# A change to a kernel

A Trainium2 kernel in raw Bass. Each change is traced through the code before it is run; then its result is given, and at the end why.

## The inputs

From the reference program:

~~~python
D_MODEL = 1024
BATCH = 1
SEQ = 1024
DEPTH = 1
GLA_HEADS = 4
GLA_DV = D_MODEL // GLA_HEADS
GLA_DK = GLA_DV // 2
GLA_RANK = 16
GLA_TAU = 16.0
GLA_CHUNK = 64
SWA_HD = 64
SWA_HEADS = D_MODEL // SWA_HD
SWA_KV_HEADS = 2
SWA_WINDOW = 128
ROPE_DIM = SWA_HD // 4
ROPE_THETA = 500000.0
D_FF = 2816
CONV_W = 3
N_BRANCH = 2
LN_EPS = 1e-5
RMS_EPS = 1e-6
ALPHA = (2.0 * DEPTH) ** 0.25
BETA = (8.0 * DEPTH) ** -0.25
N_MOD = 6
SPLITS = (
    GLA_HEADS * GLA_DK,
    GLA_HEADS * GLA_DK,
    GLA_HEADS * GLA_DV,
    GLA_HEADS * GLA_DV,
    GLA_RANK,
    SWA_HEADS * SWA_HD,
    SWA_KV_HEADS * SWA_HD,
    SWA_KV_HEADS * SWA_HD,
    N_BRANCH * D_MODEL,
)
D_IN = sum(SPLITS)
SPLIT_POINTS = tuple(int(v) for v in np.cumsum(SPLITS)[:-1])
_first_inputs = first_inputs
_narrow_inputs = first_inputs
DEPTH_2 = 2
GRID_W = 64
CTX_LEN = 256
N_EVEN = (DEPTH_2 + 1) // 2
N_ODD = DEPTH_2 // 2
NORM_EPS = 1e-6
ROPE_BASE = 10000.0
RET_HEADS = 8
RET_HD = 64
RWKV_HEADS = 8
def setup_inputs(seed=0):
    out = dict(first_inputs(seed))
    for name, value in second_inputs(seed + 1).items():
        if name != "x":
            out[name + "_2"] = value
    return out
def setup_inputs(seed=0):
    import zlib
    import numpy as np
    out = dict(_drawn_inputs(seed))
    spreads = {}
    factors = {}
    for name, (base, spread) in spreads.items():
        noise = np.random.default_rng([zlib.crc32(name.encode()), seed]).standard_normal(out[name].shape)
        drawn = base * np.exp(spread * noise) if base else spread * noise
        out[name] = __import__('jax').numpy.asarray(drawn.astype(out[name].dtype))
    for name, factor in factors.items():
        out[name] = (out[name] * factor).astype(out[name].dtype)
    return out
~~~

## The kernel

This version passes the check below. Parts that the changes do not touch are left out, as marked.

~~~python
import math
from collections import namedtuple
from contextlib import ExitStack, contextmanager
import numpy as np
import concourse.bass as bass
from concourse import mybir
F32 = mybir.dt.float32
I32 = mybir.dt.int32
U32 = mybir.dt.uint32
F32R = mybir.dt.float32r
ALU = mybir.AluOpType
ACT = mybir.ActivationFunctionType
AX_X = mybir.AxisListType.X
P = 128
D = 1024
KC = D // P
SEQ = 1024
NT = SEQ // P
CTX = 256
NTC = CTX // P
ALL = CTX + SEQ
NTA = ALL // P
# ... lines 23 to 25 left out
DMA = 16
# ... lines 27 to 30 left out
        def sb(label, shape, dt=F32):
            return mem.enter_context(nc.sbuf_tensor(f"{name}_{label}", shape, dt))
        def ps(label, shape=(P, 512), dt=F32):
# ... lines 34 to 38 left out
def rows(start, n=P):
    return bass.ds(start, n)
# ... lines 41 to 68 left out
            def _(act):
                act.wait_ge(s.c_in, DMA * M)
                act.activation(c_act[:], c_raw[:], ACT.Silu).then_inc(s.silu, 1)
# ... lines 72 to 98 left out
        def _(act):
            for k in range(kc):
                act.activation(hi[:, k, :], hT[:, k, :], ACT.Copy).then_inc(s.hi_done, 1)
        @block.vector
        def _(dve):
            for k in range(kc):
                dve.wait_ge(s.hi_done, k + 1)
                dve.tensor_tensor(lo[:, k, :], hT[:, k, :], hi[:, k, :], ALU.subtract)
            dve.drain()
# ... lines 108 to 127 left out
        def strips(eng, body, behind=None):
# ... lines 129 to 149 left out
        def _(sp):
            def load(st, par, col, wd):
                if not isinstance(st, int) or st >= 2:
                    if split:
                        sp.wait_ge(s.lo_done, st - 1)
                    else:
                        sp.wait_ge(s.mm, (st - 1) * ntiles)
                sp.dma_start(w_buf[:, par, :, :wd], w_v[:, :, bass.ds(col, wd)]).then_inc((s.w_even, s.w_odd)[par], DMA)
            strips(sp, load)
# ... lines 159 to 190 left out
        def _(act):
            act.sem_inc(s.act_free, nb // 2)
            def split_hi(st, par, col, wd):
                if split:
                    act.wait_ge((s.w_even, s.w_odd)[par], (st - par) * (DMA // 2) + DMA)
                    if not isinstance(st, int) or st >= 2:
                        act.wait_ge(s.mm, (st - 1) * ntiles)
                    act.activation(w_hi[:, par, :, :wd], w_buf[:, par, :, :wd], ACT.Copy).then_inc(s.hi_done, 1)
            strips(act, split_hi, evacuate(act, 0, s.act_free))
        @block.vector
        def _(dve):
            dve.sem_inc(s.dve_free, nb // 2)
            def split_lo(st, par, col, wd):
                if split:
                    dve.wait_ge(s.hi_done, st + 1)
                    dve.tensor_tensor(w_lo[:, par, :, :wd], w_buf[:, par, :, :wd], w_hi[:, par, :, :wd], ALU.subtract).then_inc(s.lo_done, 1)
            strips(dve, split_lo, evacuate(dve, 1, s.dve_free))
        @block.gpsimd
        def _(pool):
            def store(st, par, col, wd):
                pool.wait_ge(s.act_free, (st + 1) * half + nb // 2)
                pool.wait_ge(s.dve_free, (st + 1) * half + nb // 2)
                pool.dma_start(o_v[:, :, bass.ds(col, wd)], o_buf[:, par, :, :wd]).then_inc(
                    s.out_even if par == 0 else s.out_odd, DMA)
            strips(pool, store)
            pool.wait_ge(s.out_even, DMA * ((total + 1) // 2))
            pool.wait_ge(s.out_odd, DMA * (total // 2))
# ... lines 218 to 239 left out
    def load(eng, c):
        if c < chunks:
            col, wd = strips[c // KC]
            if c >= RAW:
                eng.wait_ge(s.g_lo, c - RAW + 1)
            eng.dma_start(raw[:, c % RAW, :wd], w_v[:, c % KC, col:col + wd]).then_inc(raw_in[c % RAW], DMA)
# ... lines 246 to 285 left out
    def store(eng, u):
        wd = strips[plan[u].strip][1]
        eng.wait_ge((s.g_act, s.g_dve)[u % 2], u // 2 + 1)
        eng.dma_start(plan[u].out, o[:, u % OUT, :wd]).then_inc(stored[u % OUT], DMA)
    def landed(eng, u):
        eng.wait_ge(stored[u % OUT], (u // OUT + 1) * DMA)
    def all_landed(eng, upto=units):
# ... lines 293 to 296 left out
def norm_stage(nc, name, ident, src, row0, ntiles, hT, tok0, norm=None, scale=None, shift=None, weight=None,
               res=None, gate=None, alpha=1.0, affine=None, keep=None, final=None, res_row0=0):
# ... lines 299 to 344 left out
        def _(sp):
            with sp.Fori(0, ntiles // 2) as i:
                for par in range(2):
                    sp.wait_ge(s.x_free, 2 * i + par + 1)
                    if res is not None:
                        sp.dma_start(r[:, par], res[bass.ds(i * (2 * P) + (res_row0 + par * P), P), :]).then_inc((s.r_even, s.r_odd)[par], DMA)
                    if keeps and final is None:
                        sp.wait_ge((s.kept_even, s.kept_odd)[par], i * DMA)
                    sp.dma_start(x[:, par], src[bass.ds(i * (2 * P) + (row0 + par * P), P), :]).then_inc((s.x_even, s.x_odd)[par], DMA)
# ... lines 354 to 359 left out
            def store(i, par):
                if keeps:
                    pool.wait_ge(s.chain, 2 * i + par + 1)
                    pool.dma_start(keep[bass.ds(i * (2 * P) + par * P, P), :],
                                   (xn if final is not None else x)[:, par]).then_inc((s.kept_even, s.kept_odd)[par], DMA)
# ... lines 365 to 451 left out
GH, GDK, GDV, CH = 4, 128, 256, 64
# ... lines 453 to 455 left out
def project_stage(nc, name, ident, parts, w, tiles, kinds, hi=None, lo=None, gates=None, alpha=1.0, affine=None, norm="rms", final=None):
# ... lines 457 to 542 left out
                if what == "norm" and tiles[t].keep is not None:
# ... lines 544 to 727 left out
    same = (j // CH) == (i // CH)
# ... lines 729 to 733 left out
    PERIOD = (("mask", 0), ("state_a", 0), ("gsum", 1), ("turn_q", 1), ("turn_k", 1), ("dmid", 1), ("exp", 1), ("attend", 0), ("kv_b", 0),
              ("mid", 1), ("gates", 0), ("silu", 1), ("ops", 1), ("kmid", 1), ("scores", 1), ("state_b", 0), ("square", 0), ("var", 0),
              ("kv_a", 1), ("y", 0), ("out", 0), ("load", 3))
# ... lines 737 to 769 left out
        sq = sb("sq", [P, GDV])
        ss = sb("ss", [P, GH])
# ... lines 772 to 780 left out
            def part(what, t):
                if what != "load":
                    return
                if t >= 3:
                    sp.wait_ge(s.kv, 2 * (t - 3) + 2)
                    sp.wait_ge(s.gated, t - 2)
                sp.dma_start(x_all[:, t % 3], P1[t * P:(t + 1) * P, 0:C_LR]).then_inc((s.x0, s.x1, s.x2)[t % 3], DMA)
# ... lines 788 to 800 left out
            def load(t):
                par, tile = t % 2, slice(t * P, (t + 1) * P)
                if t >= 2:
                    pool.wait_ge(s.e_gate, t - 1)
                pool.dma_start(ga[:, par], P1[tile, C_GA:C_GB]).then_inc((s.ga_even, s.ga_odd)[par], DMA)
                pool.dma_start(gb[:, par], P1[tile, C_GB:C_GB + D]).then_inc((s.gb_even, s.gb_odd)[par], DMA)
                pool.dma_start(yb[:, par], YB[tile, :]).then_inc((s.gb_even, s.gb_odd)[par], DMA)
# ... lines 808 to 1498 left out
        def _(sp):
            for tap in range(3):
                sp.dma_start(raw[:, tap, :], conv_w[tap].rearrange("(j p) -> j p", p=P)).then_inc(s.taps_in, DMA)
            sp.dma_start(raw[:, 3, :], conv_b.rearrange("(j p) -> j p", p=P)).then_inc(s.taps_in, DMA)
            with sp.Fori(0, FC) as j:
                sp.wait_ge(s.lo_done, j)
                for side in range(2):
                    sp.dma_start(w_buf[:, side], w_v[:, :, bass.ds(j * P + side * D_FF, P)]).then_inc(s.w_in, DMA)
# ... lines 1507 to 1567 left out
U_RQ, U_RV, U_RZ, U_WZ, U_SHIFT, SHIFT_W, EVEN_IN = 0, 1024, 1536, 2048, 2560, 1792, 4352
HN, HD = 8, 64
BWD_ORDER = [1, 0] + list(range(NTA - 1, NTC - 1, -1))
# ... lines 1571 to 1628 left out
        sq = sb("sq", [P, HN, HD])
        ss = sb("ss", [P, HN])
# ... lines 1631 to 1873 left out
def rwkv_prep_stage(nc, ident, U2p, mu, w0, w2, a0, a2, kk_w, ka, rk_w, PC, PD, t_feats, t_decay, w1, b1, f1, w2h, b2, f2, w3, t_fwd, KS):
    SLOTS = 4
    FILTER_SLOTS, SPEC_FROM = 6, 7
    UNITS = 2 * FCH * 2
    SPEC_SLOTS = NTA * SLOTS - SPEC_FROM
    NEAR = 2 * DMA
    def share(slot, slots, pieces):
# ... lines 1881 to 1893 stand in the diff
        yield "filter", 0
        for t in range(NTA):
# ... lines 1896 to 1904 left out
            if more:
                yield "mix", t + 1
                yield "low", t + 1
                yield "norm", t + 1
            yield "slot", SLOTS * t + 2
            yield "dirs", t
# ... lines 1911 to 1920 stand in the diff
# ... lines 1921 to 1927 left out
            for k in share(n - SPEC_FROM, SPEC_SLOTS, UNITS):
# ... lines 1929 to 1936 stand in the diff
        near = sb("near", [P, 2, 2, SHIFT_W])
        mu_r = sb("mu_r", [P, SHIFT_W])
        rowsb = {n: sb(n, [P, 512]) for n in ("kkr", "kar", "rkr")}
        b_rows = sb("b_rows", [P, 2, 2, 512])
        lw = sb("lw", [P, 2, 512])
        kk = sb("kk", [P, HN, HD])
        sq = sb("sq", [P, HN, HD])
        bonus = sb("bonus", [P, 512])
        ss = sb("ss", [P, HN, 1])
        td = sb("td", [P, 2, P])
        tT = sb("tT", [P, 2, P])
        sg = sb("sg", [P, 2, 2, 512])
        okk = sb("okk", [P, 2, 512])
        od = sb("od", [P, 2, 2, 3, 512])
        dots = sb("dots", [P, 2, HN])
        ksum = sb("ksum", [P, 512])
        pt = ps("pt", [P, 2, P])
        ring = [ps(f"ring{n}") for n in range(3)]
# ... lines 1955 to 1968 left out
        def _(sp):
# ... lines 1970 to 2002 left out
            def part(what, t):
# ... lines 2004 to 2017 left out
                if what == "scale" and t + 2 < NT:
                    load_dec(t + 2)
# ... lines 2020 to 2026 stand in the diff
            in_order(part)
            sp.wait_ge(s.rv_even, NTA // 2 * 2 * DMA)
            sp.wait_ge(s.rv_odd, NTA // 2 * 2 * DMA)
        @block.gpsimd
        def _(pool):
            pool.dma_start(w2s[:], w2h).then_inc(s.f_late, DMA)
# ... lines 2033 to 2066 stand in the diff
                    pool.dma_start(PC[tile, 1536:], dots[:, par]).then_inc(done, DMA)
                    pool.dma_start(PD[:, tile, :].rearrange("d p n -> p d n"), od[:, par].rearrange("p d a n -> p d (a n)")).then_inc(done, DMA)
# ... lines 2069 to 2077 left out
        def _(pe):
            def part(what, t):
                if what == "sine":
                    wt, src = ((w1s, feats[0:33]), (w2s, hid))[t]
# ... lines 2082 to 2124 left out
        def _(act):
# ... lines 2126 to 2135 left out
            def part(what, t):
# ... lines 2137 to 2152 left out
                if what == "norm":
                    act.wait_ge(s.keyed, t + 1)
                    for h in range(HN):
                        act.activation(sq[:, h], kk[:, h], ACT.Square, accum_out=ss[:, h])
                    act.drain()
                    act.activation(ss[:], ss[:], ACT.Sqrt).then_inc(s.root, 1)
# ... lines 2159 to 2164 stand in the diff
                        act.wait_ge(s.s_out, t - 1)
                    act.activation(odd[:, par], acc[:, 2 * par + 1], ACT.Copy).then_inc(s.odd_out, 1)
            in_order(part)
        @block.vector
# ... lines 2169 to 2175 stand in the diff
                    halves = lambda v: v.rearrange("p (a c) -> p a c", a=2)
                    dve.tensor_scalar(halves(ang), acc[0:64, 0:2], cols[:, 2 * t:2 * t + 1], cols[:, 2 * t + 1:2 * t + 2], ALU.add, ALU.mult)
                    dve.drain()
                    reduced_sine(dve, arg, ang, turns, 0.0)
# ... lines 2180 to 2186 stand in the diff
                    if t == 0:
                        dve.wait_ge(s.mu, DMA)
                    dve.tensor_tensor(up, up, mu_r[:], ALU.mult)
                if what == "mix":
                    dve.drain()
# ... lines 2192 to 2197 stand in the diff
                    dve.drain()
                    dve.reciprocal(ss[:], ss[:])
# ... lines 2200 to 2209 stand in the diff
                            dve.wait_ge(s.ring, use + 1)
                            dve.tensor_tensor(sg[:, n, d], ring[use % 3][:], b_rows[:, n, d], ALU.add).then_inc(s.freed, 1)
                    dve.drain()
# ... lines 2213 to 2219 stand in the diff
                    for d in range(2):
# ... lines 2221 to 2231 stand in the diff
                    dve.wait_ge(s.f_late, 2 * DMA)
                    dve.wait_ge(s.sine, 2)
                    for o in range(2):
                        ahead, back = (w3s[:, (2 * o + n) * HYW:(2 * o + n + 1) * HYW] for n in range(2))
# ... lines 2236 to 2263 left out
BASE = 16
NB = P // BASE
LEVELS = (4, 5, 6)
def rwkv_tables():
    j, t = np.arange(P)[:, None], np.arange(P)[None, :]
# ... lines 2269 to 2275 stand in the diff
        before = (j < t) if d == 0 else (j > t)
        mid = (j < 64) if d == 0 else (j >= 64)
        sums[d, :, 0] = upto.astype(np.float32) - mid
# ... lines 2279 to 2283 left out
        for n, lv in enumerate(LEVELS[:-1]):
            b = 1 << lv
# ... lines 2286 to 2315 stand in the diff
    def blocks(image):
        return image.rearrange("(q x) -> q x", x=BLOCK)[:, 0:BASE * HD].rearrange("q (r t) -> q r t", r=BASE)[:, :, 0:BASE]
    def half(image, g):
# ... lines 2319 to 2325 stand in the diff
        xd = sb("xd", [P, 2, 3, 512])
# ... lines 2327 to 2333 stand in the diff
        ew = sb("ew", [P, 4, 512])
# ... lines 2335 to 2342 left out
        T0 = sb("T0", [P, 2, HN, HD])
        TT0 = sb("TT0", [P, 2, HN, HD])
        T = sb("T", [P, HN, HD])
        TT = sb("TT", [P, HN, HD])
        TF = sb("TF", [P, 2, HN, P])
        X = sb("X", [P, HN, HD])
        M = sb("M", [P, 2, 4, P])
# ... lines 2350 to 2357 stand in the diff
        om = ps("om")
        X_ps, T_ps, TT_ps = wx[:, :, 0:256], wx[:, :, 256:512], wx[:, :, 0:256]
        C = lambda bank, h: bank[:, h // 4, (h % 4) * HD:(h % 4 + 1) * HD]
        pairwise = lambda t: t.rearrange("p (q h) t -> p q (h t)", q=2)
        by_block = lambda bank: bank[:].rearrange("p (b t) -> p b t", b=4)
        @block.sync
        def _(sp):
# ... lines 2365 to 2371 stand in the diff
                    tile = tokens(i, d)
                    wait(sp, s.gsum, (n - 1) * 3)
                    wait(sp, s.ew, n)
                    wait(sp, s.late, n - 1)
                    done = (s.in_f, s.in_b)[d]
# ... lines 2377 to 2400 left out
                if what == "inv_out":
# ... lines 2402 to 2405 left out
                    sp.dma_start(blocks(TD[d][1]), inv[:, d, 1]).then_inc((s.t_st_f, s.t_st_b)[d], DMA)
                if what == "inv_in":
                    sp.wait_ge((s.t_st_f, s.t_st_b)[d], (i + 1) * (2 * DMA))
                    if n >= 2:
                        sp.wait_ge(s.tt_out, (n - 2) * (NL - 1) + 1)
# ... lines 2411 to 2416 stand in the diff
            pool.memset(A[:], 0.0)
# ... lines 2418 to 2420 left out
            def part(what, n, i, d):
                if what == "late_keys":
                    pool.wait_ge((s.in_f, s.in_b)[d], (i + 1) * (3 * DMA))
                    pool.wait_ge(s.exps, 2 * n + 2)
                    wait(pool, s.m_mm, n - 3)
                    pool.tensor_tensor(lat[:, n % 4, 0], xd[:, d, 2], ex[:, 3], ALU.mult)
                    pool.tensor_tensor(lat[:, n % 4, 1], xd[:, d, 1], ex[:, 3], ALU.mult)
                    pool.drain()
# ... lines 2429 to 2438 stand in the diff
            def part(what, n, i, d):
# ... lines 2440 to 2452 left out
                if what in ("turn0", "turn1"):
                    first, turned = (0, s.turned0) if what == "turn0" else (2, s.turned1)
# ... lines 2455 to 2540 left out
        def _(act):
            act.wait_ge(s.init, 1)
            def part(what, n, i, d):
# ... lines 2544 to 2596 left out
                if what == "right_out":
                    act.wait_ge(s.r_mm, n + 1)
                    act.activation(R[:], ru[:], ACT.Copy).then_inc(s.r_out, 1)
                if what == "u_out":
                    act.wait_ge(s.u_mm, n + 1)
# ... lines 2602 to 2609 stand in the diff
            dve.memset(T0[:], 0.0)
# ... lines 2611 to 2627 left out
            def part(what, n, i, d):
# ... lines 2629 to 2660 left out
                if what in ("pairs0_out", "pairs1_out", "pairs2_out", "pairs3_out"):
                    k = int(what[5])
                    if k == 0:
                        dve.wait_ge(s.cleared, 1)
                        wait(dve, s.o_mm, n - 3)
# ... lines 2666 to 2668 left out
                        dve.copy_predicated(A[:, n % 4, h].rearrange("p a t -> p (a t)"), pairs[:, d], f[h % 4][:]).then_inc(s.a_out, 1)
# ... lines 2670 to 2677 stand in the diff
                        dve.wait_ge((s.t_in_f, s.t_in_b)[d], (i + 1) * (4 * DMA))
                        wait(dve, s.tf_out, n)
                    dve.wait_ge(s.t_mm, n * NL + lv + 1)
                    dve.tensor_tensor(pairwise(T), T_ps, pairwise(T if lv else T0[:, d]), ALU.add)
# ... lines 2682 to 2788 stand in the diff
HALF = NFREQ // 2
FCH = HALF // P
# ... lines 2791 to 2807 left out
    before, behind = np.ones((P, NT), np.float32), np.ones((P, NT), np.float32)
    before[0, 0] = 0.0
# ... lines 2810 to 2917 left out
        def _(act):
            def unit(u):
                gemm.split_hi(act, gemm.ahead(u))
                gemm.evacuate_act(act, u)
            for c in range(KC):
                gemm.split_hi(act, c)
            in_order(unit, lambda t, n: None, lambda n: None)
# ... lines 2925 to 3040 left out
        def _(act):
            for f in range(FCH):
                for n in range(2):
                    act.wait_ge(s.fwd_mm, 2 * f + n + 1)
                    if f:
                        act.wait_ge(s.read, f)
                    act.activation(odd[:, n], acc[f % 2][n][1][:], ACT.Copy).then_inc(s.odd_out, 1)
# ... lines 3048 to 3279 left out
    sums, ends, pairs, level, eye16 = rwkv_tables()
# ... lines 3281 to 3292 left out
        def _(dve):
            dve.memset(zero[:], 0.0).then_inc(s.zero, 1)
        @block.sync
        def _(sp):
            sp.dma_start(ident[:], t_eye).then_inc(s.id_in, DMA)
            sp.wait_ge(s.zero, 1)
            for t in padded:
                for row in (0, t.shape[0] - 1):
                    sp.dma_start(t[row:row + 1, :], zero[:, :t.shape[1]]).then_inc(s.pad_out, DMA)
            sp.wait_ge(s.id_in, DMA)
            sp.wait_ge(s.pad_out, 2 * len(padded) * DMA)
@contextmanager
def split_pair(nc, name, tokens):
    with nc.sbuf_tensor(f"{name}_hi", [P, KC, tokens], F32R) as hi, nc.sbuf_tensor(f"{name}_lo", [P, KC, tokens], F32R) as lo:
        yield hi, lo
def program(nc, T):
    def scratch(name, *shape):
        return nc.dram_tensor(name, shape, F32, kind="Internal").ap()
# ... lines 3311 to 3313 left out
    YB, Y1, X1, D1, X2 = (scratch(n, SEQ, D) for n in ("YB", "Y1", "X1", "D1", "X2"))
    U2p = scratch("U2p", ALL + 2, EVEN_IN)
    U2 = U2p[1:ALL + 1, :]
    YB2 = scratch("YB2", ALL, D)
    PC, PD = scratch("PC", ALL, 3 * 512 + HN), scratch("PD", 2, ALL, 3 * 512)
    RW = scratch("RW", 2, ALL, 512)
    AD = [scratch(f"AD{d}", HN * NB * (BASE * HD + BASE)) for d in range(2)]
    TD = [[scratch(f"TD{d}{k}", HN * NB * (BASE * HD + BASE)) for k in range(2)] for d in range(2)]
# ... lines 3322 to 3332 left out
    with nc.sbuf_tensor("ident", [P, P], F32) as ident:
# ... lines 3334 to 3348 left out
        with split_pair(nc, "h3", ALL) as (hi, lo):
# ... lines 3350 to 3354 left out
          gemm_stage(nc, "g_even", hi, lo, KC, NTA, T["even_w_in_2"][0], U2, width=384)
        retention_stage(nc, ident, U2, T["ret_decay_2"][0], T["t_rope"], T["t_dist"], T["t_qpos"], T["t_kpos"], YB2)
# ... lines 3357 to 3364 stand in the diff
                        [Kind(part2(0, who, 2), part2(1, who, 1), part2(1, who, 0), T["norm_w_2"][1]) for who in range(2)], hi, lo)
          odd_stage(nc, ident, hi, lo, T["odd_w_in_2"][0], U3, U3p, KV3, T["hy_conv_w_2"][0], T["hy_conv_b_2"][0], T["t_edges_seq"], VX,
# ... lines 3367 to 3372 left out
def kernel(**inputs):
# ... lines 3374 to 3376 left out
    arrays, T = {}, {}
    for name, a in list(inputs.items()) + list(tables().items()):
        a = np.ascontiguousarray(a)
        arrays[f"in_{name}"] = a
        T[name] = nc.dram_tensor(f"in_{name}", a.shape, mybir.dt.from_np(a.dtype), kind="ExternalInput").ap()
# ... lines 3382 to 3385 left out
~~~

## The check

Each version is built for the chip and then run in the instruction-level simulator with its race detector on. The run must end, and the outputs must be finite and agree with the reference within bounds. A version can fail by a data race, a semaphore race, a deadlock, NaN or inf, wrong values, a read of memory that it has not written, or a refusal by the build. The simulator fills memory that was never written with NaN and refuses most reads of bytes that still belong to an earlier tile.

## Change 1, to the kernel above

~~~diff
--- before.py
+++ after.py
@@ -1881,13 +1881,11 @@
         return range(slot * pieces // slots, (slot + 1) * pieces // slots) if 0 <= slot < slots else ()
     def order():
         yield "front", 0
-        yield "sum", 0
         yield "shift", 0
         yield "mix", 0
         yield "sine", 0
         yield "low", 0
         yield "norm", 0
-        yield "sum", 1
         yield "lora", 0
         yield "sine", 1
         yield "pair", 0
@@ -1911,10 +1909,7 @@
             if more:
                 yield "lora", t + 1
             yield "dots", t
-            if t + 2 < NTA:
-                yield "sum", t + 2
             yield "slot", SLOTS * t + 3
-            yield "reduce", t
         yield "spec_out", UNITS - 1
     def in_order(part):
         for what, n in order():
@@ -1929,8 +1924,8 @@
                 if k:
                     part("spec_out", k - 1)
                 part("spec", k)
-    with stage(nc, "prep", "const", "rows_in", "mu", "x_even", "x_odd", "near_even", "near_odd", "summed", "mixed", "keyed", "okk_done", "root", "tanh", "turned", "tT",
-               "ring", "freed", "lora_b", "sig", "dirs", "dotted", "k_done", "rv_even", "rv_odd", "stored_even", "stored_odd",
+    with stage(nc, "prep", "const", "rows_in", "mu", "x_even", "x_odd", "near_even", "near_odd", "mixed", "keyed", "root", "tanh", "turned", "tT",
+               "ring", "freed", "lora_b", "sig", "scaled_out", "k_done", "rv_even", "rv_odd", "stored_even", "stored_odd",
                "f_const", "f_late", "f_cols", "h_mm", "arg", "sine", "dec_even", "dec_odd", "paired", "first", "w3_mm", "scaled",
                "w_even", "w_odd", "s_mm", "odd_out", "s_out", "ks_even", "ks_odd") as (block, s, sb, ps):
         x = sb("x", [P, 2, SHIFT_W])
@@ -2020,7 +2015,7 @@
                 if what == "scale" and t == NT - 1:
                     load_w(0)
                     load_w(1)
-                if what == "reduce" and t + 2 < NTA:
+                if what == "dots" and t + 2 < NTA:
                     load_x(t + 2)
                 if what == "spec_out" and t % 4 == 3 and t // 4 + 2 < FCH:
                     load_w(t // 4 + 2)
@@ -2033,34 +2028,8 @@
             pool.dma_start(w3s, w3).then_inc(s.f_late, DMA)
             def part(what, t):
                 par = t % 2
-                r, k = x[:, par, 0:512], x[:, par, 512:1024]
-                if what == "sum":
-                    pool.wait_ge((s.near_even, s.near_odd)[par], (t // 2 + 1) * NEAR + (DMA if t >= NTC - 1 else 0))
-                    pool.tensor_tensor(near[:, par, 0], near[:, par, 0], near[:, par, 1], ALU.add)
-                    pool.drain()
-                    pool.sem_inc(s.summed, 1)
-                if what == "norm":
-                    if t == 0:
-                        pool.wait_ge(s.rows_in, 2 * DMA)
-                    else:
-                        pool.wait_ge(s.okk_done, t)
-                    pool.wait_ge(s.mixed, t + 1)
-                    pool.tensor_tensor(kk[:].rearrange("p h d -> p (h d)"), k, rowsb["kkr"][:], ALU.mult)
-                    pool.drain()
-                    pool.sem_inc(s.keyed, 1)
-                if what == "bonus":
-                    pool.tensor_tensor(bonus[:], r, rowsb["rkr"][:], ALU.mult)
-                    pool.drain()
                 if what == "dots":
-                    pool.wait_ge(s.dirs, t + 1)
-                    if t:
-                        pool.wait_ge(s.k_done, t)
-                    pool.tensor_tensor(ksum[:], od[:, par, 0, 1], od[:, par, 1, 1], ALU.add)
-                    pool.drain()
-                    pool.tensor_tensor(ksum[:], ksum[:], bonus[:], ALU.mult)
-                    pool.drain()
-                    pool.sem_inc(s.dotted, 1)
-                if what == "reduce":
+                    pool.wait_ge(s.scaled_out, t + 1)
                     pool.wait_ge(s.k_done, t + 1)
                     tile, done = slice(t * P, (t + 1) * P), (s.stored_even, s.stored_odd)[par]
                     pool.dma_start(PC[tile, 1024:1536], okk[:, par]).then_inc(done, DMA)
@@ -2159,6 +2128,10 @@
                 if what == "lora_out":
                     act.wait_ge(s.lora_b, t + 1)
                     act.activation(sg[:], sg[:], ACT.Sigmoid).then_inc(s.sig, 1)
+                    act.drain()
+                    if t >= 2:
+                        act.wait_ge((s.stored_even, s.stored_odd)[par], t // 2 * (3 * DMA))
+                    act.activation(od[:, par, :, 0], sg[:, 0], ACT.Copy, scale=-math.exp(-0.5)).then_inc(s.scaled_out, 1)
                 if what == "spec_out":
                     act.wait_ge(s.s_mm, t + 1)
                     if t >= 2:
@@ -2169,7 +2142,7 @@
         def _(dve):
             def part(what, t):
                 par = t % 2
-                k = x[:, par, 512:1024]
+                r, k = x[:, par, 0:512], x[:, par, 512:1024]
                 if what == "sine":
                     dve.wait_ge(s.f_cols, 4 * DMA)
                     dve.wait_ge(s.h_mm, t + 1)
@@ -2180,7 +2153,9 @@
                     dve.sem_inc(s.arg, 1)
                 up = near[:, par, 0]
                 if what == "shift":
-                    dve.wait_ge(s.summed, t + 1)
+                    dve.wait_ge((s.near_even, s.near_odd)[par], (t // 2 + 1) * NEAR + (DMA if t >= NTC - 1 else 0))
+                    dve.tensor_tensor(up, up, near[:, par, 1], ALU.add)
+                    dve.drain()
                     dve.wait_ge((s.x_even, s.x_odd)[par], (t // 2 + 1) * DMA)
                     dve.scalar_tensor_tensor(up, up, 0.5, x[:, par], ALU.mult, ALU.subtract)
                     dve.drain()
@@ -2192,6 +2167,12 @@
                     dve.tensor_tensor(x[:, par], x[:, par], up, ALU.add)
                     dve.drain()
                     dve.sem_inc(s.mixed, 1)
+                if what == "norm":
+                    if t == 0:
+                        dve.wait_ge(s.rows_in, 2 * DMA)
+                    dve.tensor_tensor(kk[:].rearrange("p h d -> p (h d)"), k, rowsb["kkr"][:], ALU.mult).then_inc(s.keyed, 1)
+                if what == "bonus":
+                    dve.tensor_tensor(bonus[:], r, rowsb["rkr"][:], ALU.mult)
                 if what == "okk":
                     dve.wait_ge(s.root, t + 1)
                     dve.tensor_scalar(ss[:], ss[:], 1e-12, None, ALU.max)
@@ -2200,10 +2181,12 @@
                     dve.drain()
                     if t >= 2:
                         dve.wait_ge((s.stored_even, s.stored_odd)[par], t // 2 * (3 * DMA))
-                    dve.tensor_tensor(okk[:, par].rearrange("p (h d) -> p h d", d=HD), kk[:], ss[:].broadcast_to([P, HN, HD]), ALU.mult).then_inc(s.okk_done, 1)
+                    dve.tensor_tensor(okk[:, par].rearrange("p (h d) -> p h d", d=HD), kk[:], ss[:].broadcast_to([P, HN, HD]), ALU.mult)
                 if what == "lora_out":
                     if t == 0:
                         dve.wait_ge(s.const, 7 * DMA)
+                    else:
+                        dve.wait_ge(s.scaled_out, t)
                     for n in range(2):
                         for d in range(2):
                             use = 4 * t + 2 * n + d
@@ -2213,7 +2196,6 @@
                     dve.sem_inc(s.lora_b, 1)
                 if what == "dirs":
                     dve.wait_ge(s.sig, t + 1)
-                    dve.tensor_scalar(od[:, par, :, 0], sg[:, 0], -math.exp(-0.5), None, ALU.mult)
                     for d in range(2):
                         dve.tensor_tensor(od[:, par, d, 2], okk[:, par], sg[:, 1, d], ALU.mult)
                     dve.drain()
@@ -2221,11 +2203,13 @@
                         dve.scalar_tensor_tensor(sg[:, 1, d], sg[:, 1, d], 1.0, rowsb["kar"][:], ALU.subtract, ALU.mult)
                     dve.drain()
                     for d in range(2):
-                        op = dve.scalar_tensor_tensor(od[:, par, d, 1], sg[:, 1, d], 1.0, k, ALU.add, ALU.mult)
-                    op.then_inc(s.dirs, 1)
-                    dve.drain()
-                if what == "reduce":
-                    dve.wait_ge(s.dotted, t + 1)
+                        dve.scalar_tensor_tensor(od[:, par, d, 1], sg[:, 1, d], 1.0, k, ALU.add, ALU.mult)
+                    dve.drain()
+                if what == "dots":
+                    dve.tensor_tensor(ksum[:], od[:, par, 0, 1], od[:, par, 1, 1], ALU.add)
+                    dve.drain()
+                    dve.tensor_tensor(ksum[:], ksum[:], bonus[:], ALU.mult)
+                    dve.drain()
                     dve.tensor_reduce(dots[:, par], ksum[:].rearrange("p (h d) -> p h d", d=HD), AX_X, ALU.add).then_inc(s.k_done, 1)
                     dve.drain()
                 if what == "pair":
@@ -2269,7 +2253,7 @@
     sums = np.zeros((2, P, 3, P), np.float32)
     ends = np.zeros((2, P, 2), np.float32)
     pairs = np.zeros((2, P, 4, P), np.uint32)
-    level = np.zeros((2, P, len(LEVELS) - 1, 4 * HD), np.float32)
+    level = np.zeros((2, P, len(LEVELS) - 1, HD), np.float32)
     own = (t % HD) + HD * (j // HD)
     for d in range(2):
         upto = (j <= t) if d == 0 else (j >= t)
@@ -2286,30 +2270,40 @@
             same = (j // (2 * b)) == (own // (2 * b))
             late = ((j // b) % 2) == (1 - d)
             early = ((own // b) % 2) == d
-            level[d, :, n] = np.tile((same & late & early)[:, 0:HD], 4)
+            level[d, :, n] = (same & late & early)[:, 0:HD]
     eye = np.tile(np.eye(BASE, dtype=np.float32).reshape(1, BASE * BASE), (NB * HN, 1))
     return sums, ends, pairs, level, eye
-def rwkv_stage(nc, ident, PC, PD, t_sums, t_ends, t_pairs, t_level, t_eye16, AD, TD, RW):
+def rwkv_stage(nc, ident, PC, PD, t_sums, t_ends, t_pairs, t_level, t_eye16, AD, TD, RW, U2, ln_w, ln_b, YB2):
     NL = len(LEVELS)
     UNITS = 2 * NTA
     BLOCK = BASE * HD + BASE
     HALF_IMAGE = HD // BASE * BLOCK
     halves = [slice(0, HD), slice(HD, P)]
+    passed = [max(u, BWD_ORDER.index(u)) for u in range(NTA)]
+    DONE = sorted(range(NTA), key=lambda u: passed[u])
+    GATED = [10, 12]
+    for u in DONE[2:]:
+        GATED.append(max(GATED[-1] + 1, 2 * passed[u] + 3))
     BY_TILE = [(h + 4 * (g ^ turn), g) for turn in range(2) for h in range(HN // 2) for g in range(2)]
-    PERIOD = (("inv_out", 0), ("right", -1), ("X2_out", -1), ("tri_in", 1), ("T2", -1), ("keep", -1), ("solve0", 1), ("solve1", 1), ("inv_in", 0),
-              ("right_out", -1), ("T2_out", -1), ("turn1", 2), ("turn1_out", 2), ("turn0", 2), ("X0", 0), ("X0_out", 0), ("u", -1), ("turn0_out", 2),
-              ("pairs0", 2), ("T0", 0), ("solve2", 1), ("pairs1", 2), ("u_out", -1), ("pairs0_out", 2), ("load_in", 3), ("pairs2", 2),
-              ("T0_out", 0), ("out", -1), ("pairs1_out", 2), ("solve3", 1), ("pairs3", 2), ("pairs2_out", 2), ("late_keys", 2), ("X1", 0),
+    PERIOD = (("inv_out", 0), ("right", -1), ("X2_out", -1), ("tri_in", 1), ("T2", -1), ("keep", -1), ("solve0", 1), ("solve1", 1), ("y_var", 1), ("inv_in", 0),
+              ("right_out", -1), ("T2_out", -1), ("y_root", 1), ("turn1", 2), ("turn1_out", 2), ("turn0", 2), ("X0", 0), ("X0_out", 0), ("u", -1), ("turn0_out", 2),
+              ("pairs0", 2), ("T0", 0), ("solve2", 1), ("pairs1", 2), ("u_out", -1), ("pairs0_out", 2), ("load_in", 3), ("y_load", 0), ("pairs2", 2),
+              ("T0_out", 0), ("out", -1), ("pairs1_out", 2), ("solve3", 1), ("pairs3", 2), ("pairs2_out", 2), ("y_scale", 1), ("late_keys", 2), ("X1", 0),
               ("m", -1), ("sums", 3), ("flip", 1), ("pairs3_out", 2), ("load_v", 2), ("scale", 0), ("X1_out", 0), ("out_out", -1), ("sums_out", 3),
-              ("m_out", -1), ("T1", 0), ("late", 3), ("late_out", 3), ("T1_out", 0), ("weigh", 3), ("tri_out", 2), ("X2", 0))
+              ("m_out", -1), ("y_end", 1), ("y_load_z", 0), ("y_center", 0), ("y_square", 0), ("y_bonus", 0), ("T1", 0), ("late", 3), ("late_out", 3), ("T1_out", 0),
+              ("weigh", 3), ("tri_out", 2), ("X2", 0))
     def wait(eng, sem, count):
         if count > 0:
             eng.wait_ge(sem, count)
     def in_order(part):
-        for at in range(-3, UNITS + 1):
+        for at in range(-3, GATED[-1] + 2):
             for what, ahead in PERIOD:
                 n = at + ahead
-                if 0 <= n < UNITS:
+                if what[0:2] == "y_":
+                    if at - ahead in GATED:
+                        k = GATED.index(at - ahead)
+                        part(what, k, DONE[k], k % 2)
+                elif 0 <= n < UNITS:
                     part(what, n, n // 2, n % 2)
     def tokens(i, d):
         return rows(i * P) if d == 0 else rows(BWD_ORDER[i] * P)
@@ -2319,7 +2313,8 @@
         return image.rearrange("(h g x) -> g h x", g=2, x=HALF_IMAGE)[g, :, 0:HD * HD].rearrange("h (p t) -> p h t", p=HD)
     with stage(nc, "rwkv", "const", "init", "in_f", "in_b", "v_f", "v_b", "gsum", "exps", "late", "ew", "turned0", "turned1", "turned_out", "cleared", "amat", "a_out", "mc",
                "zeroed", "a_st_f", "a_st_b", "dg_f", "dg_b", "solved", "flipped", "t_st_f", "t_st_b", "t_in_f", "t_in_b",
-               "x_mm", "x_out", "x_last", "t_mm", "tt_out", "tf_out", "tf_last", "r_mm", "r_out", "u_mm", "u_out", "o_mm", "o_out", "m_mm", "m_out", "stored_f", "stored_b") as (block, s, sb, ps):
+               "x_mm", "x_out", "x_last", "t_mm", "tt_out", "tf_out", "tf_last", "r_mm", "r_out", "u_mm", "u_out", "o_mm", "o_out", "m_mm", "m_out", "stored_f", "stored_b",
+               "y_const", "y_in", "y_in_z", "y_centered", "y_squared", "y_silu", "y_bonus", "y_var", "y_std", "y_done", "y_stored_even", "y_stored_odd") as (block, s, sb, ps):
         xr = sb("xr", [P, 512])
         xk = sb("xk", [P, 512])
         v = sb("v", [P, 4, 512])
@@ -2327,7 +2322,7 @@
         sums = sb("sums", [P, 2, 3, P])
         ends = sb("ends", [P, 2, 2])
         pairs = sb("pairs", [P, 2, 512], U32)
-        level = sb("level", [P, 2, NL - 1, 4 * HD])
+        level = sb("level", [P, 2, NL - 1, 1, 1, HD])
         eye = sb("eye", [NB * HN, BASE, BASE])
         ex = sb("ex", [P, 4, 512])
         ecol = sb("ecol", [P, 4, 4, 2])
@@ -2350,8 +2345,17 @@
         Mc = sb("Mc", [P, 2, 4, P])
         R = sb("R", [P, 512])
         U = sb("U", [P, 512])
-        O = sb("O", [P, 2, 512])
+        O = sb("O", [P, 512])
         idle = sb("idle", [P, HN])
+        yx = sb("yx", [P, 2, 512])
+        yo = sb("yo", [P, 512])
+        yv = sb("yv", [P, HN, HD])
+        yz = sb("yz", [P, 512])
+        ysq = yo.rearrange("p (h d) -> p h d", d=HD)
+        yw = sb("yw", [P, 2, 512])
+        ydot = sb("ydot", [P, HN, 1])
+        ymean = sb("ymean", [P, HN, 1])
+        yvar = sb("yvar", [P, HN, 1])
         wx = ps("wx", [P, 2, 512])
         f = [ps(f"f{i}") for i in range(4)]
         ru = ps("ru")
@@ -2365,7 +2369,7 @@
             sp.dma_start(sums[:], t_sums.rearrange("d p n t -> p d n t")).then_inc(s.const, DMA)
             sp.dma_start(ends[:], t_ends.rearrange("d p n -> p d n")).then_inc(s.const, DMA)
             sp.dma_start(pairs[:], t_pairs.rearrange("d p n t -> p d (n t)")).then_inc(s.const, DMA)
-            sp.dma_start(level[:], t_level.rearrange("d p n t -> p d n t")).then_inc(s.const, DMA)
+            sp.dma_start(level[:].rearrange("p d n a b t -> p d n (a b t)"), t_level.rearrange("d p n t -> p d n t")).then_inc(s.const, DMA)
             sp.dma_start(eye[:].rearrange("p r c -> p (r c)"), t_eye16).then_inc(s.const, DMA)
             def part(what, n, i, d):
                 if what == "load_in":
@@ -2411,6 +2415,22 @@
                     for k, dst in enumerate((T0, TT0)):
                         for g, rs in enumerate(halves):
                             sp.dma_start(dst[rs, d], half(TD[d][k], g)).then_inc((s.t_in_f, s.t_in_b)[d], DMA)
+                if what == "y_load":
+                    tile = slice(i * P, (i + 1) * P)
+                    if n >= 2:
+                        sp.wait_ge((s.y_stored_even, s.y_stored_odd)[n % 2], n // 2 * DMA)
+                    wait(sp, s.y_var, n)
+                    sp.wait_ge(s.stored_f, (i + 1) * DMA)
+                    sp.wait_ge(s.stored_b, (BWD_ORDER.index(i) + 1) * DMA)
+                    sp.dma_start(yx[:, d], RW[0, tile, :]).then_inc(s.y_in, DMA)
+                    sp.dma_start(yo[:], RW[1, tile, :]).then_inc(s.y_in, DMA)
+                if what == "y_load_z":
+                    tile = slice(i * P, (i + 1) * P)
+                    wait(sp, s.y_done, n)
+                    for dst, src in ((yv[:].rearrange("p h d -> p (h d)"), PC[tile, 512:1024]), (ydot[:, :, 0], PC[tile, 1536:1536 + HN]), (yz[:], U2[tile, U_WZ:U_SHIFT])):
+                        sp.dma_start(dst, src).then_inc(s.y_in_z, DMA)
+            sp.dma_start(yw[:, 0], ln_w.partition_broadcast(P)).then_inc(s.y_const, DMA)
+            sp.dma_start(yw[:, 1], ln_b.partition_broadcast(P)).then_inc(s.y_const, DMA)
             in_order(part)
         @block.gpsimd
         def _(pool):
@@ -2429,10 +2449,24 @@
                     pool.sem_inc(s.late, 1)
                 if what == "out_out":
                     pool.wait_ge(s.o_out, n + 1)
-                    pool.dma_start(RW[d, tokens(i, d), :], O[:, d]).then_inc((s.stored_f, s.stored_b)[d], DMA)
+                    pool.dma_start(RW[d, tokens(i, d), :], O[:]).then_inc((s.stored_f, s.stored_b)[d], DMA)
+                if what == "y_bonus":
+                    pool.wait_ge(s.y_const, 2 * DMA)
+                    pool.wait_ge(s.y_in_z, (n + 1) * (3 * DMA))
+                    pool.tensor_tensor(yv[:], yv[:], ydot[:].broadcast_to([P, HN, HD]), ALU.mult)
+                    pool.drain()
+                    vf = yv[:].rearrange("p h d -> p (h d)")
+                    pool.tensor_tensor(vf, vf, yw[:, 1], ALU.add)
+                    pool.drain()
+                    pool.sem_inc(s.y_bonus, 1)
+                if what == "y_end":
+                    pool.wait_ge(s.y_done, n + 1)
+                    pool.dma_start(YB2[i * P:(i + 1) * P, 512:1024], yx[:, d]).then_inc((s.y_stored_even, s.y_stored_odd)[d], DMA)
             in_order(part)
             pool.wait_ge(s.stored_f, NTA * DMA)
             pool.wait_ge(s.stored_b, NTA * DMA)
+            pool.wait_ge(s.y_stored_even, NTA // 2 * DMA)
+            pool.wait_ge(s.y_stored_odd, NTA // 2 * DMA)
         @block.tensor
         def _(pe):
             pe.wait_ge(s.const, 5 * DMA)
@@ -2602,8 +2636,17 @@
                     act.activation(U[:], ru[:], ACT.Copy).then_inc(s.u_out, 1)
                 if what == "out_out":
                     act.wait_ge(s.o_mm, n + 1)
-                    wait(act, (s.stored_f, s.stored_b)[d], i * DMA)
-                    act.activation(O[:, d], ru[:], ACT.Copy).then_inc(s.o_out, 1)
+                    if n:
+                        act.wait_ge((s.stored_f, s.stored_b)[1 - d], ((n - 1) // 2 + 1) * DMA)
+                    act.activation(O[:], ru[:], ACT.Copy).then_inc(s.o_out, 1)
+                if what == "y_square":
+                    act.wait_ge(s.y_centered, n + 1)
+                    act.activation(ysq, yx[:, d].rearrange("p (h d) -> p h d", d=HD), ACT.Square).then_inc(s.y_squared, 1)
+                if what == "y_root":
+                    act.wait_ge(s.y_in_z, (n + 1) * (3 * DMA))
+                    act.activation(yz[:], yz[:], ACT.Silu).then_inc(s.y_silu, 1)
+                    act.wait_ge(s.y_var, n + 1)
+                    act.activation(yvar[:], yvar[:], ACT.Sqrt).then_inc(s.y_std, 1)
             in_order(part)
         @block.vector
         def _(dve):
@@ -2670,8 +2713,8 @@
                 if what in ("X0_out", "X1_out"):
                     lv = int(what[1])
                     dve.wait_ge(s.x_mm, n * NL + lv + 1)
-                    ml = level[:, d, lv:lv + 1, :].broadcast_to([P, 2, 4 * HD])
-                    dve.tensor_tensor(pairwise(X), X_ps, ml, ALU.mult).then_inc(s.x_out, 1)
+                    ml = level[:, d, lv].broadcast_to([P, 2, 4, HD])
+                    dve.tensor_tensor(X.rearrange("p (q h) t -> p q h t", q=2), X_ps.rearrange("p q (h t) -> p q h t", t=HD), ml, ALU.mult).then_inc(s.x_out, 1)
                 if what in ("T0_out", "T1_out"):
                     lv = int(what[1])
                     if lv == 0:
@@ -2682,107 +2725,36 @@
                     dve.tensor_tensor(pairwise(TT), TT_ps, pairwise(TT if lv else TT0[:, d]), ALU.add)
                     dve.drain()
                     dve.sem_inc(s.tt_out, 1)
+                yn = yx[:, d]
+                if what == "y_center":
+                    dve.wait_ge(s.y_in, (n + 1) * (2 * DMA))
+                    dve.tensor_tensor(yn, yn, yo[:], ALU.add)
+                    dve.drain()
+                    dve.tensor_reduce(ymean[:, :, 0], yn.rearrange("p (h d) -> p h d", d=HD), AX_X, ALU.add)
+                    dve.drain()
+                    dve.tensor_scalar(ymean[:], ymean[:], 1.0 / HD, None, ALU.mult)
+                    dve.drain()
+                    dve.tensor_tensor(yn.rearrange("p (h d) -> p h d", d=HD), yn.rearrange("p (h d) -> p h d", d=HD), ymean[:].broadcast_to([P, HN, HD]), ALU.subtract).then_inc(s.y_centered, 1)
+                if what == "y_var":
+                    dve.wait_ge(s.y_squared, n + 1)
+                    dve.tensor_reduce(yvar[:, :, 0], ysq, AX_X, ALU.add)
+                    dve.drain()
+                    dve.tensor_scalar(yvar[:], yvar[:], 1.0 / HD, 64e-5, ALU.mult, ALU.add).then_inc(s.y_var, 1)
+                if what == "y_scale":
+                    dve.wait_ge(s.y_std, n + 1)
+                    dve.reciprocal(yvar[:], yvar[:])
+                    dve.drain()
+                    dve.tensor_tensor(yn.rearrange("p (h d) -> p h d", d=HD), yn.rearrange("p (h d) -> p h d", d=HD), yvar[:].broadcast_to([P, HN, HD]), ALU.mult)
+                if what == "y_end":
+                    dve.drain()
+                    dve.tensor_tensor(yn, yn, yw[:, 0], ALU.mult)
+                    dve.wait_ge(s.y_bonus, n + 1)
+                    dve.drain()
+                    dve.tensor_tensor(yn, yn, yv[:].rearrange("p h d -> p (h d)"), ALU.add)
+                    dve.wait_ge(s.y_silu, n + 1)
+                    dve.drain()
+                    dve.tensor_tensor(yn, yn, yz[:], ALU.mult).then_inc(s.y_done, 1)
             in_order(part)
-def rwkv_out_stage(nc, RW, PC, U2, ln_w, ln_b, YB2):
-    with stage(nc, "rwo", "const", "x_even", "x_odd", "bonus", "y_done", "center", "sq", "var", "std", "silu", "stored_even", "stored_odd") as (block, s, sb, ps):
-        x = sb("x", [P, 2, 2, 512])
-        v = sb("v", [P, 2, HN, HD])
-        dot = sb("dot", [P, 2, HN, 1])
-        z = sb("z", [P, 2, 512])
-        w_r = sb("w_r", [P, 512])
-        b_r = sb("b_r", [P, 512])
-        sq = sb("sq", [P, HN, HD])
-        mean = sb("mean", [P, HN, 1])
-        var = sb("var", [P, HN, 1])
-        y = sb("y", [P, 2, 512])
-        arrived = lambda eng, i, par: eng.wait_ge((s.x_even, s.x_odd)[par], i * (5 * DMA) + 5 * DMA)
-        @block.sync
-        def _(sp):
-            sp.dma_start(w_r[:], ln_w.partition_broadcast(P)).then_inc(s.const, DMA)
-            sp.dma_start(b_r[:], ln_b.partition_broadcast(P)).then_inc(s.const, DMA)
-            def load(i, par):
-                t = rows(i * (2 * P) + par * P)
-                done = (s.x_even, s.x_odd)[par]
-                if not isinstance(i, int):
-                    sp.wait_ge(s.y_done, 2 * i + (par - 1))
-                for d in range(2):
-                    sp.dma_start(x[:, par, d], RW[d, t, :]).then_inc(done, DMA)
-                sp.dma_start(v[:, par].rearrange("p h d -> p (h d)"), PC[t, 512:1024]).then_inc(done, DMA)
-                sp.dma_start(dot[:, par, :, 0], PC[t, 1536:1536 + HN]).then_inc(done, DMA)
-                sp.dma_start(z[:, par], U2[t, U_WZ:U_SHIFT]).then_inc(done, DMA)
-            load(0, 0)
-            load(0, 1)
-            with sp.Fori(1, NTA // 2) as i:
-                load(i, 0)
-                load(i, 1)
-        @block.gpsimd
-        def _(pool):
-            pool.wait_ge(s.const, 2 * DMA)
-            def bonus(i, par):
-                arrived(pool, i, par)
-                pool.tensor_tensor(v[:, par], v[:, par], dot[:, par].broadcast_to([P, HN, HD]), ALU.mult)
-                pool.drain()
-                vf = v[:, par].rearrange("p h d -> p (h d)")
-                pool.tensor_tensor(vf, vf, b_r[:], ALU.add)
-                pool.drain()
-                pool.sem_inc(s.bonus, 1)
-            def store(i, par):
-                pool.wait_ge(s.y_done, 2 * i + par + 1)
-                pool.dma_start(YB2[rows(i * (2 * P) + par * P), 512:1024], y[:, par]).then_inc((s.stored_even, s.stored_odd)[par], DMA)
-            bonus(0, 0)
-            with pool.Fori(0, NTA // 2 - 1) as i:
-                bonus(i, 1)
-                store(i, 0)
-                bonus(i + 1, 0)
-                store(i, 1)
-            bonus(NTA // 2 - 1, 1)
-            store(NTA // 2 - 1, 0)
-            store(NTA // 2 - 1, 1)
-            pool.wait_ge(s.stored_even, NTA // 2 * DMA)
-            pool.wait_ge(s.stored_odd, NTA // 2 * DMA)
-        @block.scalar
-        def _(act):
-            with act.Fori(0, NTA // 2) as i:
-                for par in range(2):
-                    arrived(act, i, par)
-                    act.activation(z[:, par], z[:, par], ACT.Silu).then_inc(s.silu, 1)
-                    act.wait_ge(s.center, 2 * i + par + 1)
-                    act.activation(sq[:], x[:, par, 0].rearrange("p (h d) -> p h d", d=HD), ACT.Square).then_inc(s.sq, 1)
-                    act.wait_ge(s.var, 2 * i + par + 1)
-                    act.activation(var[:], var[:], ACT.Sqrt).then_inc(s.std, 1)
-        @block.vector
-        def _(dve):
-            dve.wait_ge(s.const, 2 * DMA)
-            with dve.Fori(0, NTA // 2) as i:
-                for par in range(2):
-                    n = 2 * i + par + 1
-                    arrived(dve, i, par)
-                    xf = x[:, par, 0]
-                    h0 = xf.rearrange("p (h d) -> p h d", d=HD)
-                    dve.tensor_tensor(xf, xf, x[:, par, 1], ALU.add)
-                    dve.drain()
-                    dve.tensor_reduce(mean[:, :, 0], h0, AX_X, ALU.add)
-                    dve.drain()
-                    dve.tensor_scalar(mean[:], mean[:], 1.0 / HD, None, ALU.mult)
-                    dve.drain()
-                    dve.tensor_tensor(h0, h0, mean[:].broadcast_to([P, HN, HD]), ALU.subtract).then_inc(s.center, 1)
-                    dve.wait_ge(s.sq, n)
-                    dve.tensor_reduce(var[:, :, 0], sq[:], AX_X, ALU.add)
-                    dve.drain()
-                    dve.tensor_scalar(var[:], var[:], 1.0 / HD, 64e-5, ALU.mult, ALU.add).then_inc(s.var, 1)
-                    dve.wait_ge(s.std, n)
-                    dve.reciprocal(var[:], var[:])
-                    dve.drain()
-                    dve.tensor_tensor(h0, h0, var[:].broadcast_to([P, HN, HD]), ALU.mult)
-                    dve.drain()
-                    dve.tensor_tensor(xf, xf, w_r[:], ALU.mult)
-                    dve.drain()
-                    dve.wait_ge(s.bonus, n)
-                    dve.tensor_tensor(xf, xf, v[:, par].rearrange("p h d -> p (h d)"), ALU.add)
-                    dve.drain()
-                    dve.wait_ge(s.silu, n)
-                    dve.wait_ge((s.stored_even, s.stored_odd)[par], i * DMA)
-                    dve.tensor_tensor(y[:, par], xf, z[:, par], ALU.mult).then_inc(s.y_done, 1)
 O_HY, O_HZ, O_NQ, O_NK, O_NV, O_NZ, ODD_IN = 0, 1536, 2048, 2560, 3072, 3584, 4096
 HYW = 512
 NFREQ = SEQ
@@ -3357,8 +3329,7 @@
         rwkv_prep_stage(nc, ident, U2p, T["rw_mu_2"][0], T["rw_w0_2"][0], T["rw_w2_2"][0], T["rw_a0_2"][0], T["rw_a2_2"][0], T["rw_kk_2"][0],
                         T["rw_ka_2"][0], T["rw_rk_2"][0].rearrange("h d -> (h d)"), PC, PD, T["t_feats"], T["t_decay"], T["hy_w1_2"][0], T["hy_b1_2"][0], T["hy_f1_2"][0], T["hy_w2_2"][0],
                         T["hy_b2_2"][0], T["hy_f2_2"][0], T["hy_w3_2"][0], T["t_fwd"], KS)
-        rwkv_stage(nc, ident, PC, PD, T["t_sums"], T["t_ends"], T["t_pairs"], T["t_level"], T["t_eye16"], AD, TD, RW)
-        rwkv_out_stage(nc, RW, PC, U2, T["rw_ln_w_2"][0], T["rw_ln_b_2"][0], YB2)
+        rwkv_stage(nc, ident, PC, PD, T["t_sums"], T["t_ends"], T["t_pairs"], T["t_level"], T["t_eye16"], AD, TD, RW, U2, T["rw_ln_w_2"][0], T["rw_ln_b_2"][0], YB2)
         with split_pair(nc, "h4", ALL) as (hi, lo):
           project_stage(nc, "proj2", ident, [YB2], T["even_w_out_2"][0],
                         [Tile(t * P, tile(ctx, t), 1, None) for t in range(NTC)] + [Tile(CTX + t * P, tile(X2, t), 0, tile(H1, t)) for t in range(NT)],
~~~

### Trace

1. Hunks in order.
 - Prep `order()`: the "sum" and "reduce" entries go; semaphores `summed`, `okk_done`, `dirs`, `dotted` go and `scaled_out` arrives.
 - Prep SP: `load_x(t + 2)` moves to "dots". Prep Pool keeps its loads and stores; its arithmetic on `near`, `kk`, `bonus`, `ksum` moves to DVE.
 - Prep ACT: writes `od[:, par, :, 0]` from `sg[:, 0]`.
 - Tables: `level` shrinks from 4*HD to HD per row, held as `[P, 2, NL-1, 1, 1, HD]`.
 - rwkv stage: `DONE`, `GATED`, eight `y_` parts, 12 semaphores; `O` becomes one slot; `yx, yo, yv, yz, yw, ydot, ymean, yvar` are added, with `ysq` a view of `yo`.
 - `rwkv_out_stage` and its call are removed.

2. Prep, `od[..., 0]` and `sg`. ACT runs Sigmoid in place, increments `sig`, drains, waits `stored` at `t // 2 * (3 * DMA)`, then copies with a scale. At t=2 the value is 48, which is the three stores of tile 0. DVE "dirs" changes only `sg[:, 1]`, while ACT reads `sg[:, 0]`, so the bytes are disjoint. DVE "lora_out" of tile t rewrites `sg` after `wait_ge(s.scaled_out, t)`. Pool stores `od` after both `scaled_out` and `k_done` reach t+1. Closed.

3. Prep, can `kk` or `ss` be overwritten too early without `okk_done`? The okk multiply of tile t and the `kk` write of t+1 are both on DVE. The "mix" part ahead of "norm" ends in `dve.drain()`. ACT touches `ss` only after `keyed`, which follows that drain. `ksum` reads `bonus` after at least one drain, and `bonus` reads `rkr` after DVE's `rows_in` wait. Closed. The waits inside `load_x` and the near load are left out, so nothing rests on them.

4. Prep, "shift": DVE waits for the near count, adds, drains, and waits for x. At t=0 the count is 32; at t=1 it is 32+16, the formula Pool used before. Closed.

5. `level`: `level[:, d, lv]` is `[P,1,1,64]`, broadcast to `[P,2,4,64]`. `X` and `X_ps` are split into q, h, t of 2, 4, 64. That is three free dimensions, within the three-dimensional operands that the Trainium skill gives for tensor_tensor. The old table was the same 64 columns tiled four times, so the values match. One PSUM input only.

6. Single `O`. ACT for unit n waits for the other direction's store at `((n - 1) // 2 + 1) * DMA`. For n=1 that is stored_f 16; for n=2, stored_b 16; for n=19, stored_f 160. Each is exactly the preceding unit's store. Closed.

7. Schedule. `BWD_ORDER` = 1,0,9,...,2, so `passed` for tiles 0..9 is 1,1,9,8,7,6,6,7,8,9. `DONE` = 0,1,5,6,4,7,3,8,2,9 and `GATED` = 10,12,15,16,17,18,19,20,21,22. The loop's last `at` is 23, which covers 22+1. Is tile 5 available at 15? Its backward index is 6, unit 13, stored at `at`=14. Tile 9 needs forward unit 18 (`at`=19) and is loaded at 22. With k=2 at 15 and k=3 at 16, iteration 16 runs y_var(2), y_root(2), y_load(3), y_scale(2), y_end(2), y_load_z(3), y_center(3). Every wait names an earlier item, so no cycle is visible.

8. Buffer reuse in the tail. `yo` for k is loaded after `y_var` >= k, hence after the square and its reduction. `yx[:, d]` is loaded after its parity's store: k=2 waits for 16, k=8 for 64. `yv`, `ydot`, `yz` are reloaded after `y_done` >= k, which follows both the bonus and silu waits. `y_in` reaches 32(k+1) and `y_in_z` 48(k+1), and no later group is in flight before those waits pass, so the counts cannot be met by other increments. `yvar` passes DVE, ACT, DVE through `y_var` and `y_std`. The final waits of 80 per parity match five stores each. Closed.

9. `yw`, the constants. Writers: `sp.dma_start(yw[:, 0], ...)` and `yw[:, 1]`, both on `y_const`. The only wait on `y_const` is Pool's `pool.wait_ge(s.y_const, 2 * DMA)` in "y_bonus". The removed stage had `dve.wait_ge(s.const, 2 * DMA)` on DVE. Now "y_end" runs drain, `dve.tensor_tensor(yn, yn, yw[:, 0], ALU.mult)`, and only then `dve.wait_ge(s.y_bonus, n + 1)`. Does something else order the DMA before the multiply for n=0?

10. Paths into DVE before that multiply at `at`=11. `y_std` comes from ACT, which waited for `y_in_z` and `y_var`; neither carries `y_const`. `y_in` carries only the yx and yo loads. SP never waits for `y_const`. Pool acquires it in y_bonus(0), late in iteration 10. After that Pool does late_keys(13) and out_out(10). SP's load_in(14) asks for `s.late` >= 13, met by late_keys(12), before y_bonus(0). ACT's out_out(10) asks for unit 9's store, issued at `at`=10, also before y_bonus(0). Other readers of `s.late` are partly left out; the visible parts for unit 13 give no reason for one of them to return to DVE before y_end(0).

11. Does SP's issue order cover it? The constants are issued before every streamed load on the same queue. The Trainium skill says completion is not FIFO per issuing engine, and that only the full semaphore count shows landed data. So the early issue makes stale data unlikely in time, but orders nothing. From n=1 on, y_end(0)'s `y_bonus` wait covers DVE; only the first read is exposed.

12. Operands, semaphores, space. The Pool work is SBUF only, the broadcasts match the removed stage's, and the listed semaphores come to 57. The stage grows by about 9 KiB per partition; the total cannot be formed from the printed lines.

13. Forecast. Buffers, counts and gating close. The remaining fault is the first DVE read of `yw[:, 0]`, which no printed wait orders after its DMA write. Values would probably come out right in time, so the race detector would be the one to object. The doubt left is a left-out wait that carries Pool's progress to DVE. A data race is the likeliest first failure.

Verdict before the run: it fails with a data race (chance of passing: 36 in 100).

### Result

The version passed the check. It also gave the right result on a Trainium2 chip.

## Why change 1 passed

A near version deadlocked:

~~~text
DeadlockException: Deadlock detected!
simulate(): machine quiescent with 6 timeline(s) still parked — deadlock:
  Core 0: SP waits for DVE, DVE waits for SP.
  The program has branches, so an instruction said to be still to come may never run.
  Core 0: SP is stuck at I-19010 (EventSemaphore, just before kernel.py:2425): rwkv_y_var (Sem152) is 2 and must be >= 3. DVE I-27300 (TensorScalarPtr, kernel.py:2742) would add 1, but comes 33 instructions after I-27266, where DVE is stuck; 7 more instructions would add to it.
[cut]
~~~

From that version to this one:

~~~diff
--- before.py
+++ after.py
@@ -2286,7 +2286,7 @@
         GATED.append(max(GATED[-1] + 1, 2 * passed[u] + 3))
     BY_TILE = [(h + 4 * (g ^ turn), g) for turn in range(2) for h in range(HN // 2) for g in range(2)]
-    PERIOD = (("inv_out", 0), ("y_load", 0), ("right", -1), ("X2_out", -1), ("tri_in", 1), ("T2", -1), ("keep", -1), ("solve0", 1), ("solve1", 1), ("y_var", 1), ("inv_in", 0),
+    PERIOD = (("inv_out", 0), ("right", -1), ("X2_out", -1), ("tri_in", 1), ("T2", -1), ("keep", -1), ("solve0", 1), ("solve1", 1), ("y_var", 1), ("inv_in", 0),
               ("right_out", -1), ("T2_out", -1), ("y_root", 1), ("turn1", 2), ("turn1_out", 2), ("turn0", 2), ("X0", 0), ("X0_out", 0), ("u", -1), ("turn0_out", 2),
-              ("pairs0", 2), ("T0", 0), ("solve2", 1), ("pairs1", 2), ("u_out", -1), ("pairs0_out", 2), ("load_in", 3), ("pairs2", 2),
+              ("pairs0", 2), ("T0", 0), ("solve2", 1), ("pairs1", 2), ("u_out", -1), ("pairs0_out", 2), ("load_in", 3), ("y_load", 0), ("pairs2", 2),
               ("T0_out", 0), ("out", -1), ("pairs1_out", 2), ("solve3", 1), ("pairs3", 2), ("pairs2_out", 2), ("y_scale", 1), ("late_keys", 2), ("X1", 0),
               ("m", -1), ("sums", 3), ("flip", 1), ("pairs3_out", 2), ("load_v", 2), ("scale", 0), ("X1_out", 0), ("out_out", -1), ("sums_out", 3),
~~~

The easiest place to break is SP's `y_load`, which blocks the queue that also feeds the inverse pipeline. `GATED` is 10, 12, 15, 16, ..., so tail item 3 loads at iteration 16, the same iteration in which `("y_var", 1)` handles item 2. SP's `wait(sp, s.y_var, n)` then asks for 3.

In the near version `("y_load", 0)` stood right after `inv_out`, ahead of `tri_in`, `y_var` and `inv_in`. The message shows SP with `rwkv_y_var` at 2 needing 3, and the DVE increment 33 instructions beyond the point where DVE is stuck waiting for SP. DVE is stuck ahead of `y_var`, so its awaited transfer is likely one that SP issues between `y_load` and `y_var`, which points to `tri_in` (`inv_in` comes after `y_var`); the message cut does not name it. The rule comes from the code and the message: each engine runs its parts in `PERIOD` order, so a wait must name something its producer can reach without this engine's later parts.

Here `("y_load", 0)` follows `load_in`, so `tri_in`, `inv_in` and `y_var` precede it. Its other waits also look back: the store of item n-2 is issued by iteration `GATED[n-2] + 1`, and `2 * passed[u] + 3` puts both `RW` stores in an earlier iteration. `y_load_z` needs `y_done`, supplied by `y_end` just before it.

The trace in hindsight. Step 7 did check the decisive order, though without naming the SP and DVE cycle that an earlier `y_load` would make. Step 1 miscounted: `PERIOD` gains nine `y_` parts, not eight. The forecast went wrong in step 13, which rested on steps 10 and 11. Step 10 said of `y_in` that it "carries only the yx and yo loads", and step 11 said that SP's issue order "orders nothing".

For the chip, the assumption was that a full count on a later DMA never covers an earlier one. The Trainium skill's DMA page says the increment is a strongly ordered write, landing after every earlier write from that SDMA engine. Its warning concerns a later DMA on fewer engines. The `yx` and `yo` loads have 128 partitions on both sides, so each uses all 16 engines, and both are issued after the `yw` loads on SP. DVE's `dve.wait_ge(s.y_in, (n + 1) * (2 * DMA))` in `y_center` precedes `y_end`, so on the chip item 0 is covered too. The `y_in_z` loads, which step 10 also dismissed, are issued after the `yw` loads on the same queue, have 128 partitions, and reach DVE through ACT's `y_std`. The race detector passed the run, so it found an order for this read too.

To carry over. When a stage is folded into another's static schedule, check that each blocking wait on a shared queue comes after everything its producer still needs from that queue. Before calling a constant's load unordered on the chip, check whether a full count on a later 16-engine DMA of the same queue, already waited for by the reader, covers it.
